# A change to a kernel

A Trainium2 kernel in raw Bass for eight cores. Each change is traced through the code before it is run; then its result is given, and at the end why.

## The inputs

From the reference program:

~~~python
D_MODEL = 1024
BATCH = 2
SEQ = 8192
DEPTH = 1
MIX_WIDTH = D_MODEL
HEAD_DIM = 64
ATTN_WIDTH = MIX_WIDTH // 2
CONV_DIM = MIX_WIDTH - ATTN_WIDTH
N_Q_HEADS = ATTN_WIDTH // HEAD_DIM
N_KV_HEADS = 2
GQA_GROUP = N_Q_HEADS // N_KV_HEADS
KV_WIDTH = N_KV_HEADS * HEAD_DIM
N_CONV_GROUPS = CONV_DIM // HEAD_DIM
WINDOW = 128
BLOCK = 128
CONV_WIDTH = 3
NUM_BUCKETS = 32
MAX_DISTANCE = 128
D_FF = 2816
EPS = 1e-6
IN_SPLITS = (ATTN_WIDTH, ATTN_WIDTH + KV_WIDTH, ATTN_WIDTH + 2 * KV_WIDTH,
             ATTN_WIDTH + 2 * KV_WIDTH + CONV_DIM,
             ATTN_WIDTH + 2 * KV_WIDTH + 2 * CONV_DIM)
IN_COLS = ATTN_WIDTH + 2 * KV_WIDTH + 3 * CONV_DIM
kernel_name = "hymba_swa_sink_shortconv_macaron_t5bias"
def setup_inputs(seed: int = 0) -> dict:
    key = jax.random.key(seed)
    ks = jax.random.split(key, 20)
    f32 = jnp.float32
    def nrm(k, shape, scale):
        return jax.random.normal(k, shape, f32) * scale
    def gain(k, shape):
        return 1.0 + 0.02 * jax.random.normal(k, shape, f32)
    L = DEPTH
    return {
        "x": nrm(ks[0], (BATCH, SEQ, D_MODEL), 1.0),
        "rel_bias_table": nrm(ks[1], (NUM_BUCKETS, N_Q_HEADS), 0.5),
        "ffn1_norm": gain(ks[2], (L, D_MODEL)),
        "ffn1_w_gate": nrm(ks[3], (L, D_MODEL, D_FF), D_MODEL ** -0.5),
        "ffn1_w_up": nrm(ks[4], (L, D_MODEL, D_FF), D_MODEL ** -0.5),
        "ffn1_w_down": nrm(ks[5], (L, D_FF, D_MODEL), D_FF ** -0.5),
        "mix_norm": gain(ks[6], (L, D_MODEL)),
        "w_in": nrm(ks[7], (L, D_MODEL, IN_COLS), D_MODEL ** -0.5),
        "conv_w": nrm(ks[8], (L, CONV_WIDTH, CONV_DIM), CONV_WIDTH ** -0.5),
        "attn_sinks": nrm(ks[9], (L, N_Q_HEADS), 0.5),
        "attn_out_norm": gain(ks[10], (L, ATTN_WIDTH)),
        "conv_out_norm": gain(ks[11], (L, CONV_DIM)),
        "w_out": nrm(ks[12], (L, MIX_WIDTH, D_MODEL), MIX_WIDTH ** -0.5),
        "ffn2_norm": gain(ks[13], (L, D_MODEL)),
        "ffn2_w_gate": nrm(ks[14], (L, D_MODEL, D_FF), D_MODEL ** -0.5),
        "ffn2_w_up": nrm(ks[15], (L, D_MODEL, D_FF), D_MODEL ** -0.5),
        "ffn2_w_down": nrm(ks[16], (L, D_FF, D_MODEL), D_FF ** -0.5),
        "final_norm": gain(ks[17], (D_MODEL,)),
    }
~~~

## The kernel

This version passes the check below. Parts that the changes do not touch are left out, as marked.

~~~python
import math
import numpy as np
import concourse.bass as bass
import concourse.mybir as mybir
from concourse.bass_utils import run_bass_kernel_spmd
from contextlib import ExitStack
F32 = mybir.dt.float32
BF16 = mybir.dt.bfloat16
AF = mybir.ActivationFunctionType
ALU = mybir.AluOpType
D = 1024
DFF = 2816
# ... lines 13 to 27 left out
def ffn_entries(tag):
    out = []
    for p in range(NPAIR):
        out.append((tag + "g", p))
        out.append((tag + "u", p))
    for n in list(range(9, 12)) + list(range(12)):
        out.append((tag + "d", n))
# ... lines 35 to 42 left out
class Sched:
# ... lines 44 to 59 left out
    def op(self, eng, fn, reads=(), writes=(), dma=None, extra=()):
        E = self.engs[eng]
        rk, wk = set(), set()
        for v in reads:
            rk.update(v)
        for v in writes:
            wk.update(v)
        need = list(extra)
        for k in rk | wk:
            r = self.R(k)
            if r.w is not None:
                need.append(r.w)
        for k in wk:
            need.extend(self.R(k).r.values())
        if dma is not None:
            dma["count"] += 16
            tok = (dma["sem"], dma["count"], None)
        else:
            E["count"] += 1
            tok = (E["sem"], E["count"], eng)
        mx = {}
        for (sem, val, src) in need:
            if src == "pe" and eng == "pe" and dma is None:
                continue
            k = id(sem)
            if k not in mx or mx[k][1] < val:
                mx[k] = (sem, val)
        waits = []
        for k, (sem, val) in mx.items():
            if E["waited"].get(k, 0) >= val:
                continue
            E["waited"][k] = val
            waits.append((sem, val))
        E["ops"].append((waits, fn, tok))
        sid = id(tok[0])
        for k in rk:
            self.R(k).r[sid] = tok
        for k in wk:
            r = self.R(k)
            r.w = tok
            r.r = {}
        return tok
    def emit(self, block, final_waits=()):
        def runner(name):
            def body(e):
# ... lines 105 to 109 left out
                if name == "sp":
                    for (sem, val, _) in final_waits:
# ... lines 112 to 119 left out
class Ten:
# ... lines 121 to 123 left out
    def k(self, *idx):
        key = tuple((i.start, i.stop) if isinstance(i, slice) else i for i in idx)
        got = self.memo.get(key)
        if got is None:
            off = np.zeros((1,), np.int64)
            dims = list(self.shape[1:])
            full = list(idx) + [slice(None)] * (len(dims) - len(idx))
            for d, i in zip(dims, full):
                if isinstance(i, slice):
                    ar = np.arange(i.start or 0, d if i.stop is None else i.stop)
                else:
                    ar = np.array([i])
                off = (off[:, None] * d + ar[None, :]).reshape(-1)
            lo = self.addr + off * self.isz
            got = self.memo[key] = frozenset(np.unique(lo // BLK).tolist()) | frozenset(np.unique((lo + self.isz - 1) // BLK).tolist())
        return got
# ... lines 140 to 160 left out
def build_program():
# ... lines 162 to 177 left out
    with ExitStack() as es:
# ... lines 179 to 194 left out
        for i in range(2):
            rden.append(M.take(es, "rden%d_sb" % i, [128, 8, 1], F32))
# ... lines 197 to 199 left out
        def overlay(*makers):
# ... lines 201 to 208 left out
            es.enter_context(nc.sbuf_tensor("ov%d" % at0, [128, size // 4], F32))
# ... lines 210 to 232 left out
        def mk_a_mix(e):
# ... lines 234 to 238 left out
            ns["pT"] = M.take(e, "pT_sb", [128, 2, 4, 512], BF16)
# ... lines 240 to 269 left out
        cuT, vaug, uS, bS, pT = ns["cuT"], ns["vaug"], ns["uS"], ns["bS"], ns["pT"]
        B, atmp, anf, anb = ns["B"], ns["atmp"], ns["anf"], ns["anb"]
        xh, identf, hsl = ns["xh"], ns["identf"], ns["hsl"]
        psall = es.enter_context(nc.psum_tensor("psall", [128, 8, 512], F32))
        ps = [psall[:, i, :] for i in range(8)]
        def PB(*b):
            return frozenset(("ps", i) for i in b)
        S = Sched(nc, es)
# ... lines 278 to 290 left out
        def w_issue():
            while st_["issued"] < NE and st_["issued"] < st_["released"] + NSLOT:
# ... lines 293 to 295 left out
                if kind == "m":
# ... lines 297 to 299 left out
                    kk = w.k(slice(0, 2 * nch))
                else:
# ... lines 302 to 304 left out
                    kk = w.k(slice(0, 4), slice(0, c))
# ... lines 306 to 311 left out
        def release(k):
            for _ in range(k):
# ... lines 314 to 320 left out
        def w_add(n, o, i0, i1, op):
            w, c = W[n % NSLOT], w_cols(n)
            S.op("dve", lambda e: e.tensor_tensor(out=w[:, o, 0:c], in0=w[:, i0, 0:c], in1=w[:, i1, 0:c], op=op),
                 reads=[w.k(i0, slice(0, c)), w.k(i1, slice(0, c))], writes=[w.k(o, slice(0, c))])
# ... lines 325 to 334 left out
        def later(tag, fn):
            bg.append((tag, fn))
        def drain(k=1):
            for _ in range(k):
                if bg:
                    bg.pop(0)[1]()
        def flush():
            while bg:
                bg.pop(0)[1]()
        low = []
        def drain_low(k):
            for _ in range(k):
                if low:
                    low.pop(0)()
        def need(tag):
            while any(t == tag for t, _ in bg):
                bg.pop(0)[1]()
# ... lines 352 to 374 left out
        def rstd_of(b, n, scale, r):
            S.op("act", lambda e: e.activation(out=ps[b][:, 0:n], in_=ps[b][:, 0:n], func=AF.Ln, scale=scale, bias=epst[:, 0:1]),
                 reads=[PB(b), epst.k()], writes=[PB(b)])
            S.op("act", lambda e: e.activation(out=r[:, 0:n], in_=ps[b][:, 0:n], func=AF.Exp, scale=-0.5),
# ... lines 379 to 417 left out
        def put(o, ok, src, sk, scale=1.0):
            S.op("act", lambda e: e.activation(out=o, in_=src, func=AF.Copy, scale=scale), reads=[sk], writes=[ok])
# ... lines 420 to 430 left out
        jobs, pend = [], []
# ... lines 432 to 434 left out
        def sq_step(n):
            for _ in range(n):
                if jobs and len(pend) < NSQ:
                    job = jobs.pop(0)
# ... lines 439 to 442 left out
                    pend.append((job, q, now[0]))
        def flush_pend(age=0):
            while pend and now[0] - pend[0][2] >= min(age, pend[0][0][7]):
                (x, kc, t, b, start, stop, done, _), q, _ = pend.pop(0)
# ... lines 447 to 450 left out
        def all_jobs():
            while jobs or pend:
# ... lines 453 to 461 left out
        def ffn(st, tag, x, lead, lead_mid, between, has_halo, pre_jobs, after_mm, done0, done1, low_hook):
# ... lines 463 to 579 left out
            def halo_gu(j, ng, nu):
# ... lines 581 to 592 left out
                S.op("pe", mm, reads=[wg.k(slice(0, 4)), wu.k(slice(0, 4)), hh.k()], writes=[PB(b)])
                S.op("act", lambda e: e.activation(out=hsl[:], in_=ps[b][:, 0:256], func=AF.Silu), reads=[PB(b)], writes=[hsl.k()])
                S.op("dve", lambda e: e.tensor_tensor(out=ah[:, 2 * j:2 * j + 2, :].rearrange("p a b -> p (a b)"), in0=ps[b][:, 256:512],
                                                      in1=hsl[:], op=ALU.mult),
                     reads=[PB(b), hsl.k()], writes=[ah.k(slice(2 * j, 2 * j + 2))])
# ... lines 598 to 602 left out
            def row(o, t, now_=True):
                c = rcount[t]
                rcount[t] += 1
                jobs.append((x, o, t, 6 + t, c == 0, c == 7, (done0, done1)[t] if c == 7 else None, 2))
# ... lines 607 to 647 left out
            def dget(k):
                while len(dn) < 3 * k + 3:
                    dn.append(consume((tag + "d", ([9, 10, 11] + list(range(12)))[len(dn)])))
# ... lines 651 to 655 left out
            def t_sum(o, a_, b_, lo, hi):
                def ap(v):
                    return T[:, TI[v[1]], lo:hi, :] if v[0] == "t" else A[:, lo:hi, BQ[v[1]], :]
                def ke(v):
                    return T.k(TI[v[1]], slice(lo, hi)) if v[0] == "t" else A.k(slice(lo, hi), BQ[v[1]])
# ... lines 661 to 667 left out
            def plain_jg(k, t, jg, mid=None):
                n = dget(k)[jg]
                w = W[n % NSLOT]
                for o in (3, 7):
# ... lines 672 to 678 left out
                    S.op("pe", mm, reads=[w.k(2 * (o // 4) + fh, slice(0, NJ[jg] * 128)) for fh in range(2)]
# ... lines 680 to 687 left out
            def dprod(dp, P, start, then=None):
# ... lines 689 to 693 left out
                for jg in range(3):
# ... lines 695 to 711 left out
                    S.op("pe", mm, reads=[w.k(wi, slice(0, NJ[jg] * 128))] + [rk(j) for j in js(jg)], writes=[PB(b)])
# ... lines 713 to 719 left out
            def down_halo(k, dp, b):
# ... lines 721 to 730 left out
                S.op("pe", mm, reads=[W[n % NSLOT].k(slice(0, 4), slice(0, NJ[jg] * 128)) for jg, n in enumerate(ns_)] + [ah.k()], writes=[PB(b)])
# ... lines 732 to 738 left out
            jobs.extend(pre_jobs)
# ... lines 740 to 797 left out
        def mixer(st, x, norm_t1, done0, done1):
# ... lines 799 to 817 left out
            def wchunk(n, c):
                w = W[n % NSLOT]
                flat = w[:].rearrange("p a b -> p (a b)")
                return (lambda kc: flat[:, c * 1024 + kc * 128:c * 1024 + (kc + 1) * 128]), w.k(slice(2 * c, 2 * c + 2))
            def proj(wc, t, bank, c0=0, n=None, rows=None):
                n = width(t) if n is None else n
                need(("h", t))
                wf, wk = wc
                for kcs in ((0, 1, 2, 3), (4, 5, 6, 7)):
                    def mm(e, kcs=kcs):
                        for kc in kcs:
                            inst = e.matmul(ps[bank][:, 0:n], lhsT=wf(kc), rhs=h_ap(kc, t, c0, c0 + n), start=(kc == 0), stop=(kc == 7))
                        return inst
                    S.op("pe", mm, reads=[h_k(kc, t) for kc in kcs] + [wk], writes=[PB(bank)])
            def cp(eng, o, ok, i, ik):
                if eng == "act":
                    S.op("act", lambda e: e.activation(out=o, in_=i, func=AF.Copy), reads=[ik], writes=[ok])
                else:
                    S.op(eng, lambda e: e.tensor_copy(out=o, in_=i), reads=[ik], writes=[ok])
            S.op("pool", lambda e: e.memset(vaug[:], 1.0), writes=[vaug.k()])
            if st == 0:
                def halo_cols(e):
                    e.tensor_copy(out=vaug[:, 0, 0, 64:65], in_=halo[:, 0:1])
                    return e.tensor_copy(out=vaug[:, 0, 1, 64:65], in_=halo[:, 0:1])
                S.op("pool", halo_cols, reads=[halo.k()], writes=[vaug.k(0)])
            else:
                cp("pool", kT[:, 0:128], kT.k(slice(0, 128)), kprev[:], kprev.k())
                cp("pool", vaug[:, 0], vaug.k(0), vprev[:], vprev.k())
                cp("pool", cuT[:, :, 0:2], cuT.k(slice(None), slice(0, 2)), cuprev[:, :, 0:2], cuprev.k())
            n0 = consume(("m", 0))
            n1 = consume(("m", 1))
            c_k, c_v = wchunk(n0, 0), wchunk(n0, 1)
            c_q = [wchunk(n0, 2), wchunk(n1, 0), wchunk(n1, 1), wchunk(n1, 2)]
            def kv(t):
                n = width(t)
                lb0 = 0 if t == "h" else 1 + 4 * t
                nb = n // 128
                b = bankS()
                proj(c_k, t, b)
                cp("act", kT[:, lb0 * 128:lb0 * 128 + n], kT.k(slice(lb0 * 128, lb0 * 128 + n)), ps[b][:, 0:n], PB(b))
                b2 = bankS()
                def mmv(e):
                    for j in range(nb):
                        for kc in range(8):
                            inst = e.matmul(ps[b2][:, j * 128:(j + 1) * 128], lhsT=h_ap(kc, t, j * 128, (j + 1) * 128),
                                            rhs=c_v[0](kc), start=(kc == 0), stop=(kc == 7))
                    return inst
                S.op("pe", mmv, reads=hall(t) + [c_v[1]], writes=[PB(b2)])
                S.op("dve", lambda e: e.tensor_copy(out=vaug[:, lb0:lb0 + nb, :, 0:64],
                                                    in_=ps[b2][:, 0:nb * 128].rearrange("p (b k d) -> p b k d", b=nb, k=2, d=64)),
                     reads=[PB(b2), vaug.k(slice(lb0, lb0 + nb))], writes=[vaug.k(slice(lb0, lb0 + nb))])
            def qs(t):
                for c in range(4):
                    b = bankS()
                    proj(c_q[c], t, b)
                    cp("act", qT[:, c, t * 512:(t + 1) * 512], qT.k(c, slice(t * 512, (t + 1) * 512)), ps[b], PB(b))
                    drain(2)
            kv(0)
            norm_t1()
            qs(0)
            for jc in range(2):
                S.op("dve", lambda e, jc=jc: e.scalar_tensor_tensor(out=B[:, jc, :], in0=eb[:, jc, :], scalar=8.0, in1=mk[:, jc, :],
                                                                    op0=ALU.mult, op1=ALU.add),
                     reads=[eb.k(jc), mk.k(jc)], writes=[B.k(jc)])
            if st == 0:
                kv("h")
            kv(1)
            qs(1)
            release(2)
            cwide = [False]
            def cbank(pool):
                if cwide[0]:
                    return bank6()
                return bankM()
            ub_ = [0, 0]
            def conv_uc(i, t, cs):
                ub = ub_[0]
                ub_[0] ^= 1
                b1 = cbank("M")
                c0, n = (126, 2) if t == "h" else (0, 512)
# ... lines 898 to 903 stand in the diff
                S.op("dve", lambda e: e.tensor_tensor(out=cuT[:, i, d0:d0 + n], in0=ps[b2][:, 0:n], in1=uS[:, ub, 0:n], op=ALU.mult),
                     reads=[PB(b2), uS.k(ub)], writes=[cuT.k(i, slice(d0, d0 + n))])
            def conv_by(i, t, cs):
                bb = ub_[1]
                ub_[1] ^= 1
# ... lines 909 to 914 stand in the diff
                        c0 = t * 512 + r
                        inst = e.matmul(ps[by], lhsT=diag[:, i * 3 + r, :], rhs=cuT[:, i, c0:c0 + 512], start=(r == 0), stop=(r == 2))
                    return inst
                S.op("pe", mmy, reads=[diag.k(slice(3 * i, 3 * i + 3)), cuT.k(i, slice(t * 512, t * 512 + 514))], writes=[PB(by)])
                S.op("dve", lambda e: e.tensor_tensor(out=conv[:, i, t * 512:(t + 1) * 512], in0=ps[by], in1=bS[:, bb, :], op=ALU.mult),
                     reads=[PB(by), bS.k(bb)], writes=[conv.k(i, slice(t * 512, (t + 1) * 512))])
            def tsl(t):
                return slice(t * 512, (t + 1) * 512)
            def conv_norm_A(t):
                S.op("act", lambda e: e.activation(out=hq[:, t], in_=conv[:, :, tsl(t)], func=AF.Square),
                     reads=[conv.k(slice(None), tsl(t))], writes=[hq.k(t)])
            def conv_norm_B(t):
                b = bankN()
                def mmn(e):
                    for i in range(4):
                        inst = e.matmul(ps[b], lhsT=ones[:], rhs=hq[:, t, i, :], start=(i == 0), stop=(i == 3))
                    return inst
                S.op("pe", mmn, reads=[hq.k(t), ones.k()], writes=[PB(b)])
                r = next_rs()
                rstd_of(b, 512, 1.0 / 512, r)
                for i in range(4):
                    S.op("dve", lambda e, i=i: e.scalar_tensor_tensor(
                        out=mix[:, 4 + i, tsl(t)], in0=conv[:, i, tsl(t)], scalar=gains[:, G_CONVN + i:G_CONVN + i + 1], in1=r[:],
                        op0=ALU.mult, op1=ALU.mult),
                        reads=[conv.k(i, tsl(t)), r.k(), gains.k()], writes=[mix.k(4 + i, tsl(t))])
            if st == 0:
# ... lines 941 to 946 stand in the diff
                    att_n[0] += 1
                pb = pbs[lb]
                q0 = lb * 128
                ba = 2 * jc
                kcol = (lb + jc) * 128
                def mms(e):
                    for kv_ in range(2):
                        inst = e.matmul(ps[ba + kv_].rearrange("p (c q) -> p c q", c=4), lhsT=kT[kv_ * 64:(kv_ + 1) * 64, kcol:kcol + 128],
                                        rhs=qT[kv_ * 64:(kv_ + 1) * 64, 0:4, q0:q0 + 128], start=True, stop=True)
                    return inst
                S.op("pe", mms, reads=[kT.k(slice(kcol, kcol + 128)), qT.k(slice(None), slice(q0, q0 + 128))], writes=[PB(ba, ba + 1)])
# ... lines 958 to 966 stand in the diff
                    def mmpv(e, kv_=kv_):
                        for c in range(4):
                            for jc in range(2):
                                inst = e.matmul(ps[6 + kv_][:, c * 65:(c + 1) * 65],
                                                lhsT=pT[:, pb, jc * 2 + kv_, c * 128:(c + 1) * 128],
                                                rhs=vaug[:, lb + jc, kv_, 0:65], start=(jc == 0), stop=(jc == 1))
                        return inst
                    S.op("pe", mmpv, reads=[pT.k(pb), vaug.k(slice(lb, lb + 2))], writes=[PB(6 + kv_)])
                rd = rden[pb]
                def dens(e):
                    for kv_ in range(2):
                        den = ps[6 + kv_][:, 0:260].rearrange("p (c e) -> p c e", e=65)[:, :, 64:65]
                        inst = e.tensor_tensor(out=rd[:, kv_ * 4:(kv_ + 1) * 4, 0:1], in0=den, in1=esink[:, kv_ * 4:(kv_ + 1) * 4, 0:1], op=ALU.add)
                    return inst
                S.op("dve", dens, reads=[PB(6, 7), esink.k()], writes=[rd.k()])
                S.op("dve", lambda e: e.reciprocal(out=rd[:, :, 0:1], in_=rd[:, :, 0:1]), reads=[rd.k()], writes=[rd.k()])
                def normz(e):
                    for kv_ in range(2):
                        pvv = ps[6 + kv_][:, 0:260].rearrange("p (c e) -> p c e", e=65)[:, :, 0:64]
                        inst = e.tensor_tensor(
                            out=atmp[:, pb, kv_ * 256:(kv_ + 1) * 256].rearrange("p (c d) -> p c d", d=64),
                            in0=pvv, in1=rd[:, kv_ * 4:(kv_ + 1) * 4, 0:1].broadcast_to([128, 4, 64]), op=ALU.mult)
                    return inst
                S.op("dve", normz, reads=[PB(6, 7), rd.k()], writes=[atmp.k(pb)])
                s_ = sm[pb]
                S.op("act", lambda e: e.activation(out=anf[:, pb, :], in_=atmp[:, pb, :], func=AF.Square, accum_out=s_[:, 0:1]),
                     reads=[atmp.k(pb)], writes=[anf.k(pb), s_.k()])
                S.op("act", lambda e: e.activation(out=s_[:, 1:2], in_=s_[:, 0:1], func=AF.Ln, scale=1.0 / 512, bias=epst[:, 0:1]),
                     reads=[s_.k(), epst.k()], writes=[s_.k()])
                S.op("act", lambda e: e.activation(out=s_[:, 2:3], in_=s_[:, 1:2], func=AF.Exp, scale=-0.5), reads=[s_.k()], writes=[s_.k()])
            def att_N(lb):
                pb = pbs[lb]
                s_ = sm[pb]
                S.op("dve", lambda e: e.scalar_tensor_tensor(
                    out=anb[:, pb, :], in0=atmp[:, pb, :], scalar=s_[:, 2:3], in1=gattn[:], op0=ALU.mult, op1=ALU.mult),
                    reads=[atmp.k(pb), s_.k(), gattn.k()], writes=[anb.k(pb)])
            def att_C(lb):
                pb = pbs[lb]
                q0 = lb * 128
                b = bankM()
                def mmt(e):
                    for c in range(4):
                        inst = e.matmul(ps[b][:, c * 128:(c + 1) * 128], lhsT=anb[:, pb, c * 128:(c + 1) * 128], rhs=identb[:],
                                        start=True, stop=True)
                    return inst
                S.op("pe", mmt, reads=[anb.k(pb), identb.k()], writes=[PB(b)])
                S.op("dve", lambda e: e.tensor_copy(out=mix[:, 0:4, q0:q0 + 128], in_=ps[b].rearrange("p (c q) -> p c q", c=4)),
                     reads=[PB(b)], writes=[mix.k(slice(0, 4), slice(q0, q0 + 128))])
            units = []
            cs_ = {}
            def u_uc(i, t, first):
                if first:
                    n = consume(("m", 2 + i))
                    cs_[i] = [wchunk(n, c) for c in range(3)]
                    if st == 0:
                        conv_uc(i, "h", cs_[i])
                conv_uc(i, t, cs_[i])
            def u_by(i, t, last):
                conv_by(i, t, cs_[i])
                if i == 3:
                    conv_norm_A(t)
                if last:
                    release(1)
            for i in range(4):
                for t in range(2):
                    units.append(lambda i=i, t=t: u_uc(i, t, t == 0))
                for t in range(2):
                    units.append(lambda i=i, t=t: u_by(i, t, t == 1))
            nb_ = 8
            nsteps = nb_ + 2
            ncu = len(units)
            for step in range(nsteps):
                todo = ((step + 1) * ncu) // nsteps - (step * ncu) // nsteps
                if step < nb_:
# ... lines 1041 to 1061 stand in the diff
            oc = [wchunk(on[o // 3], o % 3) for o in range(8)]
            wb = [0]
            wst = {}
            def wout_half(t, o, half):
                if half == 0:
                    wst[(t, o)] = wb[0]
                    wb[0] = (wb[0] + 1) % 6
                b = wst[(t, o)]
                for kcs in ((range(4),) if half == 0 else (range(4, 6), range(6, 8))):
                    def mmo(e, kcs=kcs):
                        for kc in kcs:
                            inst = e.matmul(ps[b], lhsT=oc[o][0](kc), rhs=mix[:, kc, tsl(t)], start=(kc == 0), stop=(kc == 7))
                        return inst
                    S.op("pe", mmo, reads=[mix.k(kc, tsl(t)) for kc in kcs] + [oc[o][1]], writes=[PB(b)])
# ... lines 1076 to 1082 stand in the diff
                tick()
            def wout(t, o):
                wout_half(t, o, 0)
                wout_half(t, o, 1)
            for o in range(0, 3):
                wout_half(0, o, 0)
            conv_norm_B(0)
            for o in range(3, 6):
                wout_half(0, o, 0)
            conv_norm_B(1)
            if st == 0:
                cp("pool", kprev[:], kprev.k(), kT[:, 1024:1152], kT.k(slice(1024, 1152)))
                cp("pool", vprev[:], vprev.k(), vaug[:, 8], vaug.k(8))
                cp("pool", cuprev[:, :, 0:2], cuprev.k(), cuT[:, :, 1024:1026], cuT.k(slice(None), slice(1024, 1026)))
            for o in range(0, 6):
                wout_half(0, o, 1)
                row_flush()
            for o in range(6, 8):
                wout(0, o)
                row_flush()
            for o in range(8):
                wout(1, o)
                row_flush()
                if o >= 1:
                    drain(2)
                if o in (2, 5, 7):
                    release(1)
                if o == 2:
                    n = st_["consumed"]
                    w_sums(n)
                    w_sums(n + 1)
        def load(dst, src, sem, wk, eng="sp", extra=()):
            return S.op(eng, lambda e: e.dma_start(out=dst, in_=src), writes=[wk], dma=sem, extra=extra)
        x0, x1 = X
        toks = []
        load(gains[:, 0:NGCOL], gains_d, su["gains"], gains.k(), "act")
        for t in range(2):
            for i in range(4):
                toks.append(load(x0[:, t, 2 * i:2 * i + 2, :].rearrange("p a b -> p (a b)"), x_d[0, t][:, i * 1024:(i + 1) * 1024],
                                 xsem[4 * t + i], x0.k(t, slice(2 * i, 2 * i + 2)), "act" if t == 0 and i % 2 == 1 else "sp"))
        S.op("pool", lambda e: e.memset(ones[:], 1.0), writes=[ones.k()])
        S.op("pool", lambda e: e.memset(epst[:], EPS), writes=[epst.k()])
        S.op("act", lambda e: e.activation(out=sm[0][:, 8:9], in_=epst[:, 0:1], func=AF.Ln), reads=[epst.k()], writes=[sm[0].k()])
        gates[0] = [toks[5]]
        w_issue()
        load(xh[:].rearrange("p a b -> p (a b)"), xh_d, su["xh"], xh.k(), "sp", [(wsem[1]["sem"], 16, None)])
        load(identf[:], ident_d, su["ident"], identf.k(), "sp")
        load(gattn[:], gattn_d, su["gattn"], gattn.k(), "sp")
        load(esink[:, :, 0], sinks_d, su["sinks"], esink.k(), "sp")
        load(halo[:, 0:1], halo_d, su["halo"], halo.k(), "sp")
        def load_bias(st):
            eb, mk = MX[st]["eb"], MX[st]["mk"]
            at = [(S.engs["pe"]["sem"], S.engs["pe"]["count"], "pe")]
            load(eb[:].rearrange("p a b -> p (a b)"), bias_d, bsem[0], eb.k(), "sp", at)
            load(mk[:].rearrange("p a b -> p (a b)"), mask_d, bsem[1], mk.k(), "sp", at)
        def setup2():
            later("setup", lambda: S.op("dve", lambda e: e.tensor_copy(out=identb[:], in_=identf[:]), reads=[identf.k()], writes=[identb.k()]))
            def mkdiag(i):
                def f(e):
                    for r in range(3):
                        col = G_CONVW + r * 4 + i
                        inst = e.tensor_scalar(out=diag[:, i * 3 + r, :], in0=identf[:], scalar1=gains[:, col:col + 1],
                                               scalar2=None, op0=ALU.mult)
                    return inst
                S.op("dve", f, reads=[identf.k(), gains.k()], writes=[diag.k(slice(3 * i, 3 * i + 3))])
            for i in range(4):
                later("setup", lambda i=i: mkdiag(i))
        def norm_full(x, t, b, step=8):
            for k0 in range(0, 8, step):
                for kc in range(k0, k0 + step):
                    sq_row(x, kc, t)
                norm_mm(t, b, range(k0, k0 + step))
            r = next_rs()
            rstd_of(b, width(t), 1.0 / D, r)
            return r
        for t in range(2):
            r = norm_full(x0, t, 6 + t, 2)
            for kc in range(8):
                h_mul(x0, kc, t, G_FFN1, r)
        bg.extend(h_sums()[:3])
# ... lines 1163 to 1167 left out
        def fin_mul(st, x, kc, t, r):
# ... lines 1169 to 1172 left out
            if kc % 2 == 1:
                n = t * 4 + kc // 2
                last_out[n] = S.op("sp", lambda e: e.dma_start(out=out_d[st, t][:, (kc - 1) * 512:(kc + 1) * 512],
                                                               in_=x[:, t, kc - 1:kc + 1, :].rearrange("p a b -> p (a b)")),
                                   reads=[x.k(t, slice(kc - 1, kc + 1))], dma=osem[n])
# ... lines 1178 to 1186 left out
        for st in range(2):
# ... lines 1188 to 1209 left out
            def norm_t1(x=x):
                sq_step(3)
                flush_pend()
                assert not jobs
                drain(8)
            def ffn2_h(t, x=x):
                def f(r):
                    for kc in range(8):
                        later(("h", t), lambda kc=kc: h_mul(x, kc, t, G_FFN2, r))
                        if t == 1 and kc == 3:
                            bg.append(h_sums()[0])
# ... lines 1221 to 1223 left out
            def lead_mid2(x=x):
                sq_step(NSQ)
                flush_pend()
                assert not jobs
                bg.extend(h_sums()[1:4])
            if first:
# ... lines 1230 to 1240 left out
                def after_mm2():
                    for t in range(2):
                        for kc in range(8):
                            later(("h", t), lambda kc=kc, t=t: h_mul(x1, kc, t, G_FFN1, pre[t]))
                            if t == 1 and kc == 3:
                                bg.append(h_sums()[0])
                    bg.extend(h_sums()[1:4])
                    n = st_["consumed"] + 3
                    later_sums.append(n)
                later_sums = []
                fin_bg = []
                def fin_later(t, x=x):
                    def f(r):
                        for kc in range(8):
                            fin_bg.append(lambda kc=kc, r=r: fin_mul(0, x, kc, t, r))
# ... lines 1256 to 1283 left out
def kernel(x, rel_bias_table, ffn1_norm, ffn1_w_gate, ffn1_w_up, ffn1_w_down, mix_norm, w_in, conv_w, attn_sinks,
# ... lines 1285 to 1294 left out
    for n, (kind, p) in enumerate(fe):
# ... lines 1296 to 1299 left out
        else:
# ... lines 1301 to 1303 left out
            for q in range(4):
                for j in range(4 * jg, 4 * jg + nj):
                    f, o = 2 * j + q % 2, dp + 4 * (q // 2)
                    blk.append(Wt[kind][f * 128:(f + 1) * 128, o * 128:(o + 1) * 128])
# ... lines 1308 to 1345 left out
    for jc in range(2):
        dist = q + 128 - (jc * 128 + j)
        valid = (dist >= 0) & (dist < 128)
        biasT[:, jc] = tbl[_t5_bucket(dist)].transpose(0, 2, 1)
        maskT[:, jc] = np.where(valid[:, None, :], f32(0.0), f32(-240000.0))
# ... lines 1351 to 1356 left out
    for c in range(NCORE):
# ... lines 1358 to 1361 left out
        in_maps.append({
# ... lines 1363 to 1375 left out
~~~

## The check

Each version is built for the chip and then run in the instruction-level simulator with its race detector on. The run must end, and the outputs must be finite and agree with the reference within bounds. A version can fail by a data race, a semaphore race, a deadlock, NaN or inf, wrong values, a read of memory that it has not written, or a refusal by the build. The simulator fills memory that was never written with NaN and refuses most reads of bytes that still belong to an earlier tile.

## Change 1, to the kernel above

~~~diff
--- before.py
+++ after.py
@@ -898,6 +898,8 @@
                 proj(cs[0], t, b1, c0, n)
                 S.op("act", lambda e: e.activation(out=uS[:, ub, 0:n], in_=ps[b1][:, 0:n], func=AF.Copy),
                      reads=[PB(b1)], writes=[uS.k(ub)])
+                if t != "h":
+                    exp_now()
                 b2 = cbank("S")
                 proj(cs[1], t, b2, c0, n)
                 d0 = 0 if t == "h" else 2 + t * 512
@@ -909,6 +911,7 @@
                 b1 = cbank("M")
                 proj(cs[2], t, b1)
                 S.op("act", lambda e: e.activation(out=bS[:, bb, :], in_=ps[b1], func=AF.Copy), reads=[PB(b1)], writes=[bS.k(bb)])
+                exp_now()
                 by = cbank("S")
                 def mmy(e):
                     for r in range(3):
@@ -941,6 +944,7 @@
                 S.op("act", lambda e: e.activation(out=esink[:, :, 0:1], in_=esink[:, :, 0:1], func=AF.Exp), reads=[esink.k()], writes=[esink.k()])
             att_n = [0]
             pbs = {}
+            exps = []
             def att_A(lb, jc):
                 if jc == 0:
                     pbs[lb] = att_n[0] % 2
@@ -958,9 +962,12 @@
                 S.op("dve", lambda e: e.tensor_tensor(out=psall[:, ba:ba + 2, :], in0=psall[:, ba:ba + 2, :],
                                                       in1=B[:, jc, :].rearrange("p (a b) -> p a b", a=2), op=ALU.add),
                      reads=[PB(ba, ba + 1), B.k(jc)], writes=[PB(ba, ba + 1)])
-                S.op("act", lambda e: e.activation(out=pT[:, pb, 2 * jc:2 * jc + 2, :], in_=psall[:, ba:ba + 2, :],
-                                                   func=AF.Exp, scale=0.125),
-                     reads=[PB(ba, ba + 1)], writes=[pT.k(pb, slice(2 * jc, 2 * jc + 2))])
+                exps.append(lambda: S.op("act", lambda e: e.activation(out=pT[:, pb, 2 * jc:2 * jc + 2, :], in_=psall[:, ba:ba + 2, :],
+                                                                       func=AF.Exp, scale=0.125),
+                                         reads=[PB(ba, ba + 1)], writes=[pT.k(pb, slice(2 * jc, 2 * jc + 2))]))
+            def exp_now():
+                if exps:
+                    exps.pop(0)()
             def att_B(lb):
                 pb = pbs[lb]
                 for kv_ in range(2):
@@ -1041,21 +1048,23 @@
                     att_A(step, 0)
                 else:
                     cwide[0] = True
-                for _ in range(todo - todo // 2):
+                if 3 <= step:
+                    att_C(step - 3)
+                if 2 <= step:
+                    att_N(step - 2)
+                if units:
+                    units.pop(0)()
+                if step < nb_:
+                    att_A(step, 1)
+                for _ in range(todo - 1):
                     if units:
                         units.pop(0)()
-                if step < nb_:
-                    att_A(step, 1)
-                if 2 <= step:
-                    att_N(step - 2)
-                for _ in range(todo // 2):
-                    if units:
-                        units.pop(0)()
-                if 2 <= step:
-                    att_C(step - 2)
                 if 1 <= step < nb_ + 1:
+                    while len(exps) > 2:
+                        exp_now()
                     att_B(step - 1)
                 drain(1)
+            att_C(nb_ - 1)
             while units:
                 units.pop(0)()
             on = [consume(("m", 6)), consume(("m", 7)), consume(("m", 8))]
@@ -1076,7 +1085,7 @@
                 if half == 1:
                     S.op("dve", lambda e: e.tensor_tensor(out=x[:, t, o, :], in0=ps[b], in1=x[:, t, o, :], op=ALU.add),
                          reads=[PB(b), x.k(t, o)], writes=[x.k(t, o)])
-                    jobs.append((x, o, t, 6 + t, o == 0, o == 7, (done0, done1)[t] if o == 7 else None, 4 - 2 * t))
+                    jobs.append((x, o, t, 6 + t, o == 0, o == 7, (done0, done1)[t] if o == 7 else None, 4 if t == 0 and o < 6 else 2))
             def row_flush():
                 sq_step(2)
                 flush_pend(4)
~~~

### Trace

1. The diff, hunk by hunk.
 - conv_uc: one `exp_now()` after the uS copy, when t is not "h".
 - conv_by: one `exp_now()` after the bS copy, before bank `by` is taken.
 - a new list `exps = []` in mixer.
 - att_A: the Exp from score banks `ba, ba+1` into pT becomes a lambda appended to `exps`; `exp_now` pops the oldest.
 - step loop: att_C moves to lag 3 and att_N goes ahead of the units; one unit runs before att_A(step, 1) and todo-1 after it; `while len(exps) > 2` stands before att_B; att_C(7) follows the loop.
 - wout jobs: the age field becomes 4 for t=0, o<6, else 2.

2. Names and closures. Could `exp_now` be called before it exists, or a deferred lambda see another block's values? The conv functions close over mixer's local `exp_now`, and units run only inside the step loop, after its definition. The lambda captures `pb`, `jc` and `ba` of one att_A call, and these are never reassigned there. Both worries close. The operands of the Exp are unchanged: ScalarE reads PSUM and writes SBUF.

3. att_N and att_C order. Step s runs C(s-3), then N(s-2), then B(s-1). anb slot of block 0 is written by N(0) at step 2, read by C(0) at step 3, and rewritten by N(2) at step 4. At step 9, C(6) precedes N(7), and C(7) follows the loop. atmp and sm of slot 0 are written by B(0) at step 1, read by N(0) at step 2, and rewritten by B(2) at step 3. Each reader is recorded before the next writer, and `need.extend(self.R(k).r.values())` makes that writer wait. mix blocks 0 to 7 are all written before wout. The reorder is sound.

4. Unit counts. There are 16 units (four groups of two uc and two by) and nsteps = 10. todo for steps 0 to 9 is 1, 2, 1, 2, 2, 1, 2, 1, 2, 2, which sums to 16. Each unit calls `exp_now()` exactly once, since the "h" pass is skipped. Each step below 8 appends two Exps.

5. Which PSUM banks does a pending Exp hold? `ba = 2 * jc`: jc=0 always uses banks 0 and 1, and jc=1 always uses banks 2 and 3, for every block. The question is whether Exp(s, jc) is always recorded before the `mms` of att_A(s+1, jc), which writes the same banks with start=True.

6. Running the queue by hand, "20" meaning block 2, jc 0.
 - Step 0: A appends 00; unit 0 pops 00; A appends 01. Left: [01].
 - Step 1: A appends 10 (banks 0,1 free, as 00 is recorded); unit 1 pops 01; A appends 11; unit 2 pops 10; att_B(0). Left: [11].
 - Step 2: A appends 20; unit 3 pops 11; A appends 21; todo-1 is 0; the length is 2, so the while loop does nothing; att_B(1). Left: [20, 21].
 - Step 3: the first act is att_A(3, 0). Exp 20 is not recorded.

7. Does anything pop 20 between att_B(1) and att_A(3, 0)? Only `drain(1)` lies there, and it pops `bg`, not `exps`. The line before att_A(step, 0) is `if step < nb_:`. Nothing pops it. So `mms` of block 3 enters the PE queue first, and the DVE bias add of block 3 follows.

8. What the tracker does with it. When Exp 20 is finally recorded in step 3's first unit, `self.R(k).w` for banks 0,1 is the DVE add of block 3. The Exp waits for that add and reads block 3's biased scores into `pT[:, 0, 0:2, :]`, the slot block 2 will use. The matmul of block 3 waits only on the last writer, block 2's DVE add, because no reader was registered. Every access has an order, so this gives neither a race nor a bank conflict, only the wrong contents.

9. A middle trip and the last. Step 3 continues: 20 popped, then att_A(3, 1) overwrites banks 2,3 before 21 is recorded; unit 5 pops 21, leaving [30, 31]; att_B(2) multiplies block 3's probabilities with block 2's values. Step 4 repeats this for block 3. At step 5: append 50, pop 40, append 51, then the while loop pops 41 from [41, 50, 51], leaving [50, 51]. Steps 6 and 7 begin with two pending too. So the probabilities of blocks 2 to 6 come from the following block's scores. At step 8 no att_A runs; units pop 70 and 71, but `cwide[0] = True` sends conv projections to `bank6()`, which may name banks 0 to 3 while those Exps pend. The body of bank6 is left out, so block 7 stays open.

10. Could the wrong order end as a hang, NaN or unwritten read instead? Every wait is on a token recorded earlier in one program order, so no cycle forms. att_B(s-1) always finds both pT halves recorded, as the queue then holds only block s. The substituted scores went through the same bias and mask add, with masked entries near -240000 before scale 0.125, so Exp gives 0 or an ordinary finite number. The denominator also adds `esink`, which is an exponential and positive. All values stay finite.

11. Size of the error. Blocks 2 to 6 of 8 per mixer pass use another block's softmax weights, both key halves, for all heads. The attention output is then normalised to unit scale and goes through w_out into the residual, so the error is comparable with the branch itself, not rounding.

12. The wout age field. `flush_pend` tests `min(age, ...)` on the head of a FIFO. Smaller ages for t=0, o=6 and 7 emit their matmuls earlier, and order and start/stop flags hold. This closes.

13. Weighing. The certain fault, in both passes, is att_A(3, 0) overwriting banks 0,1 before Exp 20 is queued. Its dependencies are complete, so the run should finish with finite outputs that disagree with the reference.

Verdict before the run: it gives wrong values (chance of passing: 3 in 100).

### Result

The version failed with a data race.

~~~text
PsumBankConflict: PSUM bank conflict (core 0): Activation READ(psall) and the earlier DVE READ(psall) both use PSUM bank 1, partitions 0-31, and nothing orders them: the earlier instruction is DVE instruction #387 and engine Activation is only synchronized with DVE instructions through #384.
Prior Instruction I-9530 : DVE TensorTensor out=[dt.bfloat16@cuT_sb_set+3456:[[4608, 128], [1, 2]]] in=[dt.float32@psall_set+512:[[4096, 128], [1, 2]], dt.float32@uS_sb_set+512:[[1024, 128], [1, 2]]] op=AluOpType.mult  update:S[s_dve]++1
Current Instruction I-7505 : ACT Activation out=[dt.bfloat16@pT_sb_set+2048:[[4096, 128], [1, 1024]]] in=[dt.float32@psall_set:[[4096, 128], [1, 1024]], 0, 0.125, 0] func=ActivationFunctionType.Exp  update:S[s_act]++1
~~~

## Trying a fix

The later access is the Exp from banks 0 and 1 into `pT` at +2048, slot 1, jc 0. DVE #387 reads two columns of bank 1 into `cuT` at +3456, the halo product of i=3; Activation is ordered only through #384. Unit 12 opens step 8 with `cwide[0] = True`. Its "h" pass skips `exp_now()`, so Exp(7,0) is still queued when a projection overwrites bank 1; the Exp then orders behind that writer, not its DVE reader. The `exps.append` line sets this off. Steps 6 to 9 name the same slip at `att_A` and leave block 7 open. A repair must record each Exp before its banks are rewritten: cap the queue at one in `att_A`, and empty it before `cwide` widens. That keeps the deferral elsewhere.

~~~diff
--- before.py
+++ after.py
@@ -953,4 +953,6 @@
                 q0 = lb * 128
                 ba = 2 * jc
+                while len(exps) > 1:
+                    exp_now()
                 kcol = (lb + jc) * 128
                 def mms(e):
@@ -1048,4 +1050,6 @@
                     att_A(step, 0)
                 else:
+                    while exps:
+                        exp_now()
                     cwide[0] = True
                 if 3 <= step:
~~~

At att_A(s, 0) at most Exp(s-1, 1) stays queued, on banks 2 and 3; at att_A(s, 1) at most Exp(s, 0), on banks 0 and 1. Both halves of block s-1 are therefore recorded before its att_B, and step 8 starts empty. Slot reuse in `pT` keeps its order. The remaining risk is in left-out lines: `bankM` must, as is likely, avoid banks 0 to 3, and the earlier norm flush must be harmless. Those risks look small. Chance of passing: 88 in 100.

The patched version passed the check.

The run confirms that the simulated conflict and the wrong contents are gone; the version was not run on a chip. The patch cures both. It gives up the later placement of Exps 20 to 71; `while len(exps) > 2` no longer pops anything. No run tested either hunk alone. "step 8 starts empty" is loose: it starts with 70 and 71, emptied before its first unit. That `bankM` avoids banks 0 to 3 was guessed from left-out lines.

## Why change 1 failed

`op` makes a read wait only on `r.w`; `r.r` is consulted only for `wk`. Two readers of one bank on different engines, with no write of the bank between them, are therefore left unordered, unless other waits link them. The Trainium skill's PSUM page does not allow two engines to access one bank × quadrant together, reads included.

Before the change each Exp was recorded directly after its bias add, so any later writer of those banks waited for it, and that writer's readers came after it.

The overwritten scores of blocks 2 to 6 follow from the other half of the rule: a writer can wait only for readers already recorded.

A chip is harmed: the Exp reads the halo pass's projection results in the first two columns of bank 1 as scores, and the PSUM page says colliding reads return wrong data.

The trace in hindsight. Step 8 says "Every access has an order, so this gives neither a race nor a bank conflict". That holds for what it lists: `mms`, the bias add and the Exp on the score banks. Step 13 generalised it to the whole version with "Its dependencies are complete", which is false.

Step 9 reached the place, with 70 and 71 pending and `bank6()` possibly naming banks 0 to 3, but left it open without asking about reader against reader. The halo pass with `if t != "h":`, the DVE multiply on `ps[b2]` and the next `exp_now()` would have shown the pair. Step 10 then said that the substituted scores went through the same bias and mask add, which is not true of what Exp 70 reads in the first two columns of bank 1.

Step 13 ranked only wrong values. The queue recount holds: blocks 2 to 6 do lose their scores. The failing run did not show that outcome, because the conflict is reported first. In the patched version `att_A` records its matmuls with at most one Exp pending, and not one whose banks it takes.

To carry over. When a PSUM read is deferred past other work, list every later user of its banks, including those behind a bank-pool switch, and check readers on different engines against each other, because a tracker that orders reads only after writers leaves that pair free unless a write between them or other waits link the two.
